# A change to a kernel

A Trainium2 kernel in raw Bass. Each change is traced through the code before it is run; then its result is given, and at the end why.

## The inputs

From the reference program:

~~~python
D_MODEL = 2048
BATCH = 1
SEQ = 256
DEPTH = 2
EPS = 1e-6
NEG_INF = -1e30
HEAD_DIM_A = 64
N_Q_HEADS_A = (D_MODEL // 2) // HEAD_DIM_A
N_KV_HEADS_A = N_Q_HEADS_A // 8
Q_PER_KV_A = N_Q_HEADS_A // N_KV_HEADS_A
WIDTH_A = N_Q_HEADS_A * HEAD_DIM_A
KV_WIDTH_A = N_KV_HEADS_A * HEAD_DIM_A
WINDOW = 128
CHUNK_B = 128
WIDTH_B = D_MODEL // 2
N_GROUPS_B = 8
GROUP_B = WIDTH_B // N_GROUPS_B
HEAD_K_C = 128
HEAD_V_C = 128
WIDTH_C = D_MODEL // 2
N_HEADS_C = WIDTH_C // HEAD_V_C
KEY_WIDTH_C = N_HEADS_C * HEAD_K_C
WIDTH_D = D_MODEL // 2
N_HEADS_D = 4
KEY_WIDTH_D = WIDTH_D // 2
HEAD_K_D = KEY_WIDTH_D // N_HEADS_D
HEAD_V_D = WIDTH_D // N_HEADS_D
GATE_RANK_D = 16
GATE_LOGIT_NORM_D = 16.0
LA_CHUNK = 64
PLE_DIM = 256
N_EVEN = (DEPTH + 1) // 2
N_ODD = DEPTH // 2
EVEN_SPLITS = (WIDTH_A, KV_WIDTH_A, KV_WIDTH_A, WIDTH_A, WIDTH_B, WIDTH_B, WIDTH_B)
IN_EVEN = sum(EVEN_SPLITS)
IN_ODD = sum(ODD_SPLITS)
MIX_EVEN = WIDTH_A + WIDTH_B
MIX_ODD = WIDTH_C + WIDTH_D
def setup_inputs(seed: int = 0) -> dict:
    key = jax.random.key(seed)
    ks = jax.random.split(key, 24)
    f32 = jnp.float32
    nrm = lambda k, shape, scale: jax.random.normal(k, shape, f32) * scale
    gain = lambda k, shape: 1.0 + 0.02 * jax.random.normal(k, shape, f32)
    return {
        'x': nrm(ks[0], (BATCH, SEQ, D_MODEL), 1.0),
        'p': nrm(ks[1], (DEPTH, BATCH, SEQ, PLE_DIM), 1.0),
        'norm_mix': gain(ks[2], (DEPTH, D_MODEL)),
        'w_in_even': nrm(ks[3], (N_EVEN, D_MODEL, IN_EVEN), D_MODEL ** -0.5),
        'sinks_a': nrm(ks[4], (N_EVEN, N_Q_HEADS_A), 0.5),
        'vnorm_b': gain(ks[5], (N_EVEN, WIDTH_B)),
        'w_spatial_b': nrm(ks[6], (N_EVEN, N_GROUPS_B, CHUNK_B, CHUNK_B), CHUNK_B ** -0.5),
        'b_spatial_b': 1.0 + nrm(ks[7], (N_EVEN, N_GROUPS_B, CHUNK_B), 0.02),
        'w_out_even': nrm(ks[8], (N_EVEN, MIX_EVEN, D_MODEL), MIX_EVEN ** -0.5),
        'w_in_odd': nrm(ks[9], (N_ODD, D_MODEL, IN_ODD), D_MODEL ** -0.5),
        'lower_bounds_c': nrm(ks[10], (DEPTH, KEY_WIDTH_C), 0.5),
        'onorm_c': gain(ks[11], (N_ODD, WIDTH_C)),
        'w_gate_up_d': nrm(ks[12], (N_ODD, GATE_RANK_D, KEY_WIDTH_D), GATE_RANK_D ** -0.5),
        'b_gate_d': nrm(ks[13], (N_ODD, KEY_WIDTH_D), 0.1),
        'onorm_d': gain(ks[14], (N_ODD, WIDTH_D)),
        'w_out_odd': nrm(ks[15], (N_ODD, MIX_ODD, D_MODEL), MIX_ODD ** -0.5),
        'w_ple_proj': nrm(ks[16], (DEPTH, PLE_DIM, D_MODEL), PLE_DIM ** -0.5),
        'ple_norm': gain(ks[17], (DEPTH, D_MODEL)),
        'ple_gate_norm': gain(ks[18], (DEPTH, D_MODEL)),
        'w_ple_gate': nrm(ks[19], (DEPTH, D_MODEL, D_MODEL), D_MODEL ** -0.5),
        'final_norm': gain(ks[20], (D_MODEL,)),
    }
def setup_inputs(seed=0):
    import zlib
    import numpy as np
    out = dict(_drawn_inputs(seed))
    spreads = {}
    factors = {'norm_mix': 2.688,
     'sinks_a': 35.23,
     'vnorm_b': 28.745,
     'b_spatial_b': 8.0,
     'onorm_c': 200.0,
     'b_gate_d': 4.55,
     'onorm_d': 200.0,
     'ple_norm': 93.127,
     'ple_gate_norm': 64.0,
     'final_norm': 23.783}
    for name, (base, spread) in spreads.items():
        noise = np.random.default_rng([zlib.crc32(name.encode()), seed]).standard_normal(out[name].shape)
        drawn = base * np.exp(spread * noise) if base else spread * noise
        out[name] = __import__('jax').numpy.asarray(drawn.astype(out[name].dtype))
    for name, factor in factors.items():
        out[name] = (out[name] * factor).astype(out[name].dtype)
    return out
~~~

## The kernel

This version passes the check below. Parts that the changes do not touch are left out, as marked.

~~~python
from contextlib import ExitStack
import concourse.bass as bass
from concourse import mybir
P = 128
F32 = mybir.dt.float32
F32R = mybir.dt.float32r
I32 = mybir.dt.int32
ALU = mybir.AluOpType
ACT = mybir.ActivationFunctionType
AX = mybir.AxisListType
EPS = 1e-6
NEG_INF = -1e30
D_MODEL = 2048
SEQ = 256
TILES = SEQ // P
KT = D_MODEL // P
COLS = 512
K_PER_SLOT = 2
SLOTS = KT // K_PER_SLOT
RING = 4
CHUNKS = D_MODEL // COLS
PLE = 256
HEADS_A, KV_A, HD_A = 16, 2, 64
GROUPS_B = 8
WIDTH_B = D_MODEL // 2
LEVELS = (128, 64, 32, 16, 8, 4, 2, 1)
SCALE_LA = float(P) ** -0.5
LN_LEAST = 2.0 ** -63
EVEN_IN = [(1024, 256), (0, 512), (512, 512)] + [(1280 + 512 * i, 512) for i in range(8)]
# ... lines 30 to 35 left out
C_MIX, C_GATE, C_ONORM = 0, 2 * KT, 4 * KT
C_BSP = C_ONORM + KT
C_LB = C_BSP + GROUPS_B
C_BG = C_LB + 16
N_ROWS = C_BG + 4
PLAN = ([("in0", i) for i in range(len(EVEN_IN))] + [("e0", i) for i in range(CHUNKS)]
        + [("out0", i) for i in range(CHUNKS)] + [("gate0", i) for i in range(CHUNKS)]
        + [("in1", i) for i in range(len(ODD_IN))]
        + [("e1", i) for i in range(CHUNKS)] + [("out1", i) for i in range(CHUNKS)]
        + [("gate1", i) for i in range(CHUNKS)])
NUMBER = {c: n for n, c in enumerate(PLAN)}
def slots_of(c):
    return 1 if c[0] in ("e0", "e1") else SLOTS
# ... lines 49 to 55 stand in the diff
M0_USES = ([f"S{u}" for u in range(len(UNITS))]
           + [f"A{n}{a}" for n in range(GROUPS_LA) for a in ["d0", "d1", *range(len(LEVELS))]] + [f"AV{i}" for i in (1, 3, 5, 7)])
M1_USES = [f"O{u}" for u in range(len(UNITS))] + [f"mix{i}" for i in range(4)] + ["up0", "up1"] + [f"AV{i}" for i in (0, 2, 4, 6)]
T_NO, M0_NO, M1_NO = ({u: i for i, u in enumerate(x)} for x in (T_USES, M0_USES, M1_USES))
SPLITS = {**{f"x{c}": (0, 4 * c, C_MIX + 4 * c) for c in range(CHUNKS)}, "p0": ("p", 0, None),
          "ya0": (1, 0, None), "ya1": (1, 4, None), "yb0": (1, 8, None), "yb1": (1, 12, None),
          **{f"out0{c}": (0, 4 * c, C_GATE + 4 * c) for c in range(CHUNKS)},
          **{f"gate0{c}": (1, 4 * c, C_MIX + KT + 4 * c) for c in range(CHUNKS)},
          "p1": ("p", 0, None), **{f"yo{c}": (0, 4 * c, C_ONORM + 4 * c) for c in range(CHUNKS)},
          **{f"out1{c}": (1, 4 * c, C_GATE + KT + 4 * c) for c in range(CHUNKS)}}
SPLIT_NO = {u: i for i, u in enumerate(["x0", "x1", "x2"] + [u for u in T_USES[1:] if u in SPLITS])}
STATS = [("X", 2, D_MODEL), ("V", 4, WIDTH_B), ("E0", 8, D_MODEL), ("H0", 8, D_MODEL), ("H1", 8, D_MODEL),
         ("E1", 8, D_MODEL), ("H2", 8, D_MODEL), ("H3", 8, D_MODEL)]
# ... lines 69 to 75 stand in the diff
    return SLOTS * (O_F[n] + 1) + 1
def av_place(i):
    return AT_AV + SLOTS * (i // 2) + 2 * (i % 2)
def av_heads(i):
    c = i // 2
    return (4, P, 4 * c) if c < 2 else (2, 2 * P, 8 + 2 * (c - 2))
def trunk(nc, x, p, norm_mix, w_in_even, sinks_a, vnorm_b, w_spatial_b, b_spatial_b, w_out_even,
          w_in_odd, lower_bounds_c, onorm_c, w_gate_up_d, b_gate_d, onorm_d, w_out_odd,
          w_ple_proj, ple_norm, ple_gate_norm, w_ple_gate, final_norm, out):
    with ExitStack() as ctx:
        def sb(name, shape, dt=F32):
            return ctx.enter_context(nc.sbuf_tensor(name, shape, dt))
        def sem(name):
            return ctx.enter_context(nc.semaphore(name))
        raw = sb("raw", [P, RING, K_PER_SLOT * COLS])
        whi = sb("whi", [P, RING, K_PER_SLOT * COLS], F32R)
        wlo = sb("wlo", [P, RING, K_PER_SLOT * COLS], F32R)
        h = sb("h", [P, TILES, D_MODEL])
# ... lines 94 to 98 left out
        ident = sb("ident", [P, P])
        ones = sb("ones", [P, P])
        cols = sb("cols", [P, N_ROWS])
# ... lines 102 to 127 left out
        rows = work[0:N_ROWS, 7680:7680 + P]
        level_buf = [flat(e)[:, 1024 * i:1024 * (i + 1)] for i in range(4)]
        wsp = part(11776, GROUPS_B, P)
# ... lines 131 to 140 left out
        O = part(11776, TILES, D_MODEL)
        pin1 = part(0, TILES, PLE)
        sgate = [part(5120 + 1024 * i, TILES, COLS) for i in range(2)]
        gbc = work[:, 13824:15872]
        ms = small[:, 0:64].rearrange("p (r t c) -> p r t c", r=8, t=2)
# ... lines 146 to 151 left out
        nmax, dsink, esink, psumr, rinv = (heads_of(136 + 32 * i, HEADS_A) for i in range(5))
        oms, ovar, orstd = (heads_of(296 + 24 * i, 12) for i in range(3))
        lb_max, lb_a, lb_b, lb_sum, lb, omlb = (small[:, 368 + 8 * i:376 + 8 * i] for i in range(6))
        acc = [[ctx.enter_context(nc.psum_tensor(f"acc{a}{t}", [P, COLS], F32)) for t in range(2)] for a in range(2)]
        T = [ctx.enter_context(nc.psum_tensor(f"T{i}", [P, COLS], F32)) for i in range(2)]
        M0 = ctx.enter_context(nc.psum_tensor("M0", [P, COLS], F32))
        M1 = ctx.enter_context(nc.psum_tensor("M1", [P, COLS], F32))
# ... lines 159 to 169 stand in the diff
            sem(n) for n in ("cols_full", "cols_made", "spatial_masked", "lb_shifted", "lb_exps"))
        squares, mean_made, rstd_made = sem("squares"), sem("mean_made"), sem("rstd_made")
        kpad_made, scores_shifted, probs_made, ga_made, y_gated, v_normed = (
            sem(n) for n in ("kpad_made", "scores_shifted", "probs_made", "ga_made", "y_gated", "v_normed"))
        sig_made, f_made, ln_made, abs_made, lv_sub, lv_exp, lv_mul, o_squares, o_rstd = (
            sem(n) for n in ("sig_made", "f_made", "ln_made", "abs_made", "lv_sub", "lv_exp", "lv_mul",
                             "o_squares", "o_rstd"))
        e_scaled, h_gated, h_gained = sem("e_scaled"), sem("h_gated"), sem("h_gained")
        normed = [sem("normed0"), sem("normed1")]
        dve_step, act_step, pool_step = sem("dve_step"), sem("act_step"), sem("pool_step")
        def source(c, s):
# ... lines 181 to 189 left out
            r0 = s * K_PER_SLOT * P
            return w[r0:r0 + K_PER_SLOT * P, c0:c0 + n].rearrange("(k p) n -> p k n", p=P)
        def slot_view(ring, c, s):
            n = EVEN_IN[c[1]][1] if c[0] == "in0" else ODD_IN[c[1]][1] if c[0] == "in1" else COLS
            r = (FIRST_SLOT[c] + s) % RING
            return ring[:, r, 0:K_PER_SLOT * n].rearrange("p (k n) -> p k n", n=n)
# ... lines 196 to 199 left out
        def wait_use(eng, s, table, name):
            eng.wait_ge(s, table[name] + 1)
        def wait_rstd(eng, name):
            eng.wait_ge(rstd_made, STAT_NO[name] + 1)
        banks = {"x1": (M0, M1), "x2": acc[1]}
        def av_bank(i):
            return (M1, m1_full, m1_read, M1_NO) if i % 2 == 0 else (M0, m0_full, m0_read, M0_NO)
        def level_views(a, m):
            return a.rearrange("p (b z m) -> p b z m", z=2, m=m)
# ... lines 209 to 230 stand in the diff
            sp.dma_start(vgain, vnorm_b[0].partition_broadcast(P)).then_inc(vgain_in, 16)
            weights(PLAN[0], RING)
            for c in PLAN[1:]:
                weights(c)
                if c == ("out0", 0):
                    wait_use(sp, m1_read, M1_NO, "mix3")
                    sp.dma_start(gbc, ple_norm[0].partition_broadcast(P)).then_inc(gain_in, 16)
                    sp.dma_start(upw[:], w_gate_up_d[0]).then_inc(up_in, 16)
                    wait_use(sp, t_full, T_NO, "ya1")
                    sp.dma_start(pin1, p[1, 0].rearrange("(t p) d -> p t d", p=P)).then_inc(p_in, 16)
                if c == ("out1", 0):
                    wait_use(sp, t_full, T_NO, "yo3")
                    sp.dma_start(gbc, ple_norm[1].partition_broadcast(P)).then_inc(gain_in, 16)
                if c == ("gate1", 0):
                    sp.wait_ge(e_scaled, 2 * CHUNKS)
                    sp.dma_start(gbc, final_norm.partition_broadcast(P)).then_inc(gain_in, 16)
            for half in range(2):
                for t in range(TILES):
                    sp.wait_ge(normed[t], half + 1)
                    cs = slice(half * 1024, (half + 1) * 1024)
                    sp.dma_start(out[0, t * P:(t + 1) * P, cs], e[:, t, cs]).then_inc(stored, 16)
            sp.wait_ge(stored, 16 * 2 * TILES)
        @block.tensor
        def _(pe):
            def take_T(name):
                if T_NO[name]:
                    pe.wait_ge(t_read, T_NO[name])
            def turn(name, src):
                B = banks.get(name, T)
                if B is T:
                    take_T(name)
                for k in range(4):
                    for t in range(TILES):
# ... lines 264 to 269 stand in the diff
                for k in range(PLE // P):
                    for t in range(TILES):
                        last = nc.tensor.transpose(T[0][:, k * SEQ + t * P:k * SEQ + (t + 1) * P],
                                                   src[:, t, k * P:(k + 1) * P], ident[:])
                last.then_inc(t_full, 1)
            def slot(c, s, hi, lo):
# ... lines 276 to 279 left out
                for k in range(k_n):
                    first, final = s == 0 and k == 0, s == slots_of(c) - 1 and k == k_n - 1
                    for t in range(TILES):
                        o = acc[NUMBER[c] % 2][t][:, 0:w]
                        xh, xl = (b[:, K_PER_SLOT * s + k, t * P:(t + 1) * P] for b in (hi, lo))
                        nc.tensor.matmul(o, xh, wl[:, k, :], start=first, stop=False)
                        nc.tensor.matmul(o, xl, wh[:, k, :], start=False, stop=False)
                        last = nc.tensor.matmul(o, xh, wh[:, k, :], start=False, stop=final)
                last.then_inc(slot_used, 1)
            def chunk(c, buf, late=None, between=lambda s: None):
                if NUMBER[c] >= 2:
                    wait_read(pe, PLAN[NUMBER[c] - 2])
# ... lines 292 to 297 stand in the diff
                wait_use(pe, t_read, T_NO, f"p{layer}")
                for i in range(CHUNKS):
                    wait_read(pe, PLAN[NUMBER[(f"e{layer}", i)] - 2])
                    slot((f"e{layer}", i), 0, phi, plo)
            def scores(u):
                b, heads = UNITS[u]
                if u == 0:
                    wait_use(pe, t_read, T_NO, "q1")
# ... lines 306 to 312 left out
            def turn_probs(u):
                pe.wait_ge(probs_made, u + 1)
                take_T(f"P{u}")
                for i in range(4):
                    last = nc.tensor.transpose(T[0][:, i * P:(i + 1) * P], Pm[:, u % 2, i * P:(i + 1) * P], ident[:])
                last.then_inc(t_full, 1)
            def values(u):
                b, heads = UNITS[u]
                wait_use(pe, t_read, T_NO, f"P{u}")
                if u:
                    wait_use(pe, m1_read, M1_NO, f"O{u - 1}")
                for i, hd in enumerate(heads):
                    v0 = P + (hd // 8) * HD_A
                    for j in range(b + 1):
                        q = (i * (b + 1) + j) * P
                        last = nc.tensor.matmul(M1[:, i * HD_A:(i + 1) * HD_A], PT[:, u % 2, q:q + P],
                                                kv[:, j, v0:v0 + HD_A], start=(j == 0), stop=(j == b))
                last.then_inc(m1_full, 1)
            def mix(i):
                t, half = i // 2, i % 2
                pe.wait_ge(m1_read, M1_NO[f"mix{i}"])
                for g in range(4 * half, 4 * half + 4):
                    last = nc.tensor.matmul(M1[:, (g % 4) * P:(g % 4 + 1) * P], wT[:, g, :],
                                            v_b[:, t, g * P:(g + 1) * P], start=True, stop=True)
# ... lines 337 to 342 stand in the diff
                    pe.wait_ge(wsp_in, 16)
                    take_T("wsp")
                    for g in range(GROUPS_B):
                        last = nc.tensor.transpose(T[g // 4][:, (g % 4) * P:(g % 4 + 1) * P], wsp[:, g, :], ident[:])
                    last.then_inc(t_full, 1)
                if at == AT_K:
                    pe.wait_ge(kpad_made, 1)
                    take_T("k")
                    for g in range(KV_A):
                        for z in range(2):
                            for t in range(TILES):
                                last = nc.tensor.transpose(T[g][:, z * SEQ + t * P:z * SEQ + (t + 1) * P],
                                                           kpad[:, t, g, z, :], ident[:])
                    last.then_inc(t_full, 1)
                for c in range(2):
                    if at == AT_Q + SLOTS * c:
                        wait_read(pe, ("in0", E_Q + c))
                        turn(f"q{c}", qo[:, :, c * COLS:(c + 1) * COLS])
                for u in range(len(UNITS)):
# ... lines 362 to 371 left out
                for m in range(4):
                    if at == AT_MIX + m:
                        if m == 0:
                            pe.wait_ge(v_normed, TILES)
# ... lines 376 to 380 left out
            def level(n, i):
                m, X = LEVELS[i], level_buf[i % 4]
# ... lines 383 to 419 left out
            def odd(i, s):
                at = SLOTS * i + s
                if at == 2:
                    pe.wait_ge(h_gated, CHUNKS)
# ... lines 424 to 426 left out
                for n in range(GROUPS_LA):
                    b = group_start(n)
                    if at == b + G_F:
                        wait_read(pe, ("in1", O_F[n]))
                        turn(f"f{n}", zf)
                        if n == 2:
                            pe.wait_ge(up_in, 16)
# ... lines 434 to 448 left out
                if at == AT_GLR:
                    wait_read(pe, ("in1", O_GLR))
                    take_T("glr")
                    for t in range(TILES):
                        last = nc.tensor.transpose(T[0][0:GLR, t * P:(t + 1) * P], glr[:, t, :], ident[:])
                    last.then_inc(t_full, 1)
# ... lines 455 to 457 left out
                for c in range(2):
                    if at == AT_YO + SLOTS * c:
                        turn_o(c)
            def turn_out(layer, c):
                wait_read(pe, (f"out{layer}", c))
                turn(f"out{layer}{c}", h[:, :, c * COLS:(c + 1) * COLS])
            def turn_gate(c):
# ... lines 465 to 476 stand in the diff
            pe.wait_ge(y_gated, 4)
            turn("yb1", u_b[:, :, COLS:2 * COLS])
            for c in range(CHUNKS):
                chunk(("out0", c), 1, late=None if c else "yb1",
                      between=lambda s: turn_out(0, c - 1) if c and s == 2 else None)
            for c in range(CHUNKS):
# ... lines 483 to 490 left out
            for c in range(CHUNKS):
                chunk(("out1", c), 0, late=None if c else "yo3",
                      between=lambda s: turn_out(1, c - 1) if c and s == 2 else turn_o(3) if c == 0 and s == 3 else None)
            for c in range(CHUNKS):
# ... lines 495 to 497 left out
        def _(act):
            steps = [0]
            sq_n, o_sq_n = [0], [0]
            def link(ins):
                steps[0] += 1
                ins.then_inc(act_step, 1)
                act.wait_ge(act_step, steps[0])
            def split_w(c, s):
                n = FIRST_SLOT[c] + s
                act.wait_ge(landed[n % RING], 16 * (n // RING + 1))
                if n >= RING:
                    act.wait_ge(slot_used, n - RING + 1)
                nc.scalar.activation(slot_view(whi, c, s), slot_view(raw, c, s), ACT.Copy).then_inc(hi_made, 1)
            def split_T(name):
                buf, k0, gain = SPLITS[name]
                B = banks.get(name, T)
                if B is T:
                    wait_use(act, t_full, T_NO, name)
                else:
                    act.wait_ge(x_turned, ["x1", "x2"].index(name) + 1)
                if gain is None:
                    hi = phi if buf == "p" else bhi[buf]
                    for i in range(1 if buf == "p" else 2):
                        last = nc.scalar.activation(hi[:, k0 + 2 * i:k0 + 2 * i + 2, :].rearrange("p a b -> p (a b)"),
                                                    T[i][:], ACT.Copy)
                else:
                    if gain == C_MIX:
                        act.wait_ge(cols_made, 1)
                    for k in range(4):
                        last = nc.scalar.activation(bhi[buf][:, k0 + k, :], B[k // 2][:, (k % 2) * SEQ:(k % 2 + 1) * SEQ],
                                                    ACT.Copy, scale=cols[:, gain + k:gain + k + 1])
                last.then_inc(t_hi, 1)
            def square(src, dst):
                if sq_n[0]:
                    act.wait_ge(squares, sq_n[0])
# ... lines 533 to 535 left out
                nc.scalar.activation(junk[:, 0:src.shape[-1]], src, ACT.Square, accum_out=dst).then_inc(squares, 1)
            def square_chunk(src, stat, c):
                for t in range(TILES):
                    square(src[:, t, c * COLS:(c + 1) * COLS], ms[:, STAT_NO[stat], t, c:c + 1])
            def read_out(c, dst, func, stat):
                wait_chunk(act, c)
                wait_rstd(act, stat)
                for t in range(TILES):
                    last = nc.scalar.activation(dst(t), acc[NUMBER[c] % 2][t][:, 0:dst(t).shape[-1]], func,
                                                scale=rstd[:, STAT_NO[stat], t:t + 1])
                last.then_inc(acc_read[NUMBER[c] % 2], 1)
            def softmax(u):
                b, heads = UNITS[u]
                act.wait_ge(scores_shifted, u + 1)
                nk = P * (b + 1)
                for i, hd in enumerate(heads):
                    s = Pm[:, u % 2, i * nk:(i + 1) * nk]
                    nc.scalar.activation(s, s, ACT.Exp, bias=nmax[:, b, hd:hd + 1], accum_out=psumr[:, b, hd:hd + 1])
                hs = slice(heads[0], heads[-1] + 1)
# ... lines 555 to 560 stand in the diff
                    act.wait_ge(lb_shifted, 1)
                    nc.scalar.activation(small[:, 376:392], small[:, 376:392], ACT.Exp).then_inc(lb_exps, 1)
                if s == 1 and i:
                    c = i - 1
                    if c == E_KV:
                        read_out(("in0", c), lambda t: kv[:, t, :], ACT.Copy, "X")
                    for first, dst, func in ((E_Q, qo, ACT.Copy), (E_GA, ga, ACT.Copy), (E_U, u_b, ACT.Gelu),
                                             (E_VB, v_b, ACT.Gelu)):
                        if first <= c < first + 2:
                            o = (c - first) * COLS
                            read_out(("in0", c), lambda t: dst[:, t, o:o + COLS], func, "X")
                    if c == E_GB:
                        read_out(("in0", c), lambda t: sg0[:, t, :], ACT.Silu, "X")
                if at == AT_K + 2:
                    wait_use(act, t_full, T_NO, "k")
                    for g in range(KV_A):
                        last = nc.scalar.activation(kT[:, g].rearrange("p z n -> p (z n)"), T[g][:], ACT.Copy)
                    last.then_inc(t_read, 1)
                for c in range(2):
                    if at == AT_Q + SLOTS * c + 2:
                        wait_use(act, t_full, T_NO, f"q{c}")
# ... lines 582 to 584 left out
                        last.then_inc(t_read, 1)
                for u in range(len(UNITS)):
                    if at == AT_SCORES + 2 * u + 2:
                        softmax(u)
                    if at == AT_TURN + 2 * u + 2:
                        wait_use(act, t_full, T_NO, f"P{u}")
                        if u >= 2:
                            wait_use(act, m1_full, M1_NO, f"O{u - 2}")
                        nc.scalar.activation(PT[:, u % 2, :], T[0][:], ACT.Copy).then_inc(t_read, 1)
# ... lines 594 to 617 left out
            def square_gate(layer, c):
                act.wait_ge(h_gated, CHUNKS * layer + c + 1)
                square_chunk(h, f"H{2 * layer + 1}", c)
            def odd(i, s):
# ... lines 622 to 632 left out
                if at == AT_GLR + 2:
                    wait_use(act, t_full, T_NO, "glr")
                    nc.scalar.activation(glrT[:], T[0][0:GLR, 0:SEQ], ACT.Copy).then_inc(t_read, 1)
                for n in range(GROUPS_LA):
                    b = group_start(n)
                    if at == b + G_F + 2 and n < 2:
                        wait_use(act, t_full, T_NO, f"f{n}")
                        for j in range(2):
                            last = nc.scalar.activation(lv[:, 0, j * COLS:(j + 1) * COLS], T[j][:], ACT.Sigmoid)
                        last.then_inc(t_read, 1)
# ... lines 643 to 645 left out
                    if at == b + G_F + 2 and n == 2:
                        wait_use(act, t_full, T_NO, "f2")
# ... lines 648 to 650 left out
                        last.then_inc(t_read, 1)
# ... lines 652 to 661 left out
                    if at == b + G_Q + 2:
                        wait_use(act, t_full, T_NO, f"g{n}")
# ... lines 664 to 668 left out
                        last.then_inc(t_read, 1)
                    for j in range(len(LEVELS)):
                        if at == b + G_LEVEL + 2 * j - 3:
                            act.wait_ge(lv_sub, n * len(LEVELS) + j + 1)
                            X = level_buf[j % 4]
                            if j == 0:
# ... lines 675 to 677 left out
                                nc.scalar.activation(level_views(X, P)[:, :, 1, :], gg[:, :, P:SEQ], ACT.Exp).then_inc(lv_exp, 1)
                            else:
                                nc.scalar.activation(X, X, ACT.Exp).then_inc(lv_exp, 1)
# ... lines 681 to 689 left out
            def square_o(j):
# ... lines 691 to 693 left out
                act.wait_ge(squares, sq_n[0])
                for k in range(n_heads):
# ... lines 696 to 698 left out
                    nc.scalar.activation(junk[:, 0:dv], bank[:, k * dv:(k + 1) * dv], ACT.Square,
                                         accum_out=oms[:, j % 2, first + k:first + k + 1]).then_inc(o_squares, 1)
            def read_odd(c):
# ... lines 702 to 716 left out
                if c in (O_Q[0], O_F[0]):
                    wait_use(act, t_full, T_NO, "p1")
                elif c in O_Q or c in O_F:
                    wait_use(act, t_full, T_NO, f"g{O_Q.index(c) - 1}" if c in O_Q else f"f{O_F.index(c) - 1}")
                elif c < O_V + 2:
                    wait_use(act, t_full, T_NO, ("g2", "f2")[c - O_V])
# ... lines 723 to 726 left out
            def embed_and_out(layer, last_of_in):
# ... lines 728 to 731 left out
                for c in range(CHUNKS):
                    for s in range(SLOTS):
# ... lines 734 to 739 left out
                        elif layer:
# ... lines 741 to 744 left out
                            if s == 5:
                                split_T("yo3")
                            if s in (3, 4, 6, 7):
                                read_embed(layer, (3, 4, 6, 7).index(s))
                        else:
                            if s == 2:
                                split_T("yb1")
                            if s >= 4:
                                read_embed(layer, s - 4)
            def gate_phase(layer):
                for c in range(CHUNKS):
                    for s in range(SLOTS):
                        split_w((f"gate{layer}", c), s)
                        if s == 1 and c == 0:
                            read_outproj(layer, 3)
                        if s == 4 and c == 0:
                            split_T(f"out{layer}3")
                        if s == 1 and c:
                            read_gate(layer, c - 1)
                        if s == 3 and c:
# ... lines 765 to 783 stand in the diff
                read_out(("in0", E_GB + 1), lambda t: sg0[:, t, :], ACT.Silu, "X")
            embed_and_out(0, last_gate_b)
            gate_phase(0)
            for i in range(len(ODD_IN)):
                for s in range(SLOTS):
                    split_w(("in1", i), s)
# ... lines 790 to 795 left out
            act.wait_ge(h_gained, TILES * CHUNKS)
            for half in range(2):
                o = e[:, 1, half * 1024:(half + 1) * 1024]
                nc.scalar.activation(o, o, ACT.Copy, scale=rstd[:, STAT_NO["H3"], 1:2]).then_inc(normed[1], 1)
        @block.vector
        def _(dve):
            steps = [0]
            def link(ins):
                steps[0] += 1
                ins.then_inc(dve_step, 1)
                dve.wait_ge(dve_step, steps[0])
            def split_w(c, s):
                n = FIRST_SLOT[c] + s
                dve.wait_ge(hi_made, n + 1)
                if n >= RING:
                    dve.wait_ge(slot_used, n - RING + 1)
                nc.vector.tensor_tensor(slot_view(wlo, c, s), slot_view(raw, c, s), slot_view(whi, c, s).bitcast(F32),
                                        ALU.subtract).then_inc(lo_made, 1)
            def split_T(name):
                buf, k0, gain = SPLITS[name]
                dve.wait_ge(t_hi, SPLIT_NO[name] + 1)
                B = banks.get(name, T)
                hi, lo = (phi, plo) if buf == "p" else (bhi[buf], blo[buf])
                if gain is None:
                    for i in range(1 if buf == "p" else 2):
                        ks = slice(k0 + 2 * i, k0 + 2 * i + 2)
                        last = nc.vector.tensor_tensor(flat(lo[:, ks, :]), T[i][:], flat(hi[:, ks, :]).bitcast(F32),
                                                       ALU.subtract)
                else:
                    for k in range(4):
                        last = nc.vector.scalar_tensor_tensor(
# ... lines 827 to 834 stand in the diff
                nc.vector.tensor_reduce(mean[:, i, :], ms[:, i], AX.X, ALU.add).then_inc(mean_made, 1)
            def shift_scores(u):
                b, heads = UNITS[u]
                n, nk = len(heads), P * (b + 1)
                hs = slice(heads[0], heads[-1] + 1)
                wait_use(dve, m0_full, M0_NO, f"S{u}")
                if u >= 2:
                    wait_use(dve, t_full, T_NO, f"P{u - 2}")
# ... lines 843 to 847 left out
                link(nc.vector.tensor_reduce(nmax[:, b, hs], S, AX.X, ALU.max, negate=True))
                link(nc.vector.tensor_tensor(nmax[:, b, hs], nmax[:, b, hs], nsink[:, hs], ALU.min))
                nc.vector.tensor_tensor(dsink[:, b, hs], nmax[:, b, hs], nsink[:, hs], ALU.subtract).then_inc(scores_shifted, 1)
            def attention_out(u):
                b, heads = UNITS[u]
# ... lines 853 to 855 left out
                link(nc.vector.tensor_tensor(rinv[:, b, hs], psumr[:, b, hs], esink[:, b, hs], ALU.add))
                link(nc.vector.reciprocal(rinv[:, b, hs], rinv[:, b, hs]))
                wait_use(dve, m1_full, M1_NO, f"O{u}")
                o = qo[:, b, heads[0] * HD_A:(heads[-1] + 1) * HD_A].rearrange("p (n d) -> p n d", d=HD_A)
                nc.vector.tensor_tensor(o, M1[:, 0:n * HD_A].rearrange("p (n d) -> p n d", d=HD_A),
                                        rinv[:, b, hs].unsqueeze(2).to_broadcast([P, n, HD_A]), ALU.mult).then_inc(m1_read, 1)
            def gate_b(c):
                wait_read(dve, ("in0", E_GB + c))
                wait_use(dve, m1_read, M1_NO, "mix3")
                ub = u_b[:, :, c * COLS:(c + 1) * COLS]
# ... lines 866 to 871 stand in the diff
                    wait_use(dve, t_full, T_NO, "wsp")
                    for j in range(2):
                        last = nc.vector.tensor_copy(flat(wT[:, 4 * j:4 * j + 4, :]), T[j][:])
                    last.then_inc(t_read, 1)
                    dve.wait_ge(lb_exps, 1)
                    link(nc.vector.tensor_tensor(lb_sum, lb_a, lb_b, ALU.add))
                    link(nc.vector.reciprocal(lb_sum, lb_sum))
                    link(nc.vector.tensor_tensor(lb, lb_b, lb_sum, ALU.mult))
                    link(nc.vector.tensor_scalar(omlb, lb, -1.0, 1.0, ALU.mult, ALU.add))
                    dve.wait_ge(sink_in, 16)
                    link(nc.vector.tensor_scalar(nsink[:], nsink[:], -1.0, None, ALU.mult))
# ... lines 883 to 896 left out
                for c in range(2):
                    if at == AT_YA - 1 + c:
                        dve.wait_ge(ga_made, c + 1)
                        wait_use(dve, m1_read, M1_NO, f"O{len(UNITS) - 1}")
# ... lines 901 to 906 left out
                if at == AT_MIX - 1:
                    wait_rstd(dve, "V")
                    dve.wait_ge(vgain_in, 16)
# ... lines 910 to 939 left out
            def scale_embed(layer, i):
                if i == 0:
                    row_mean(f"E{layer}")
                    wait_rstd(dve, f"E{layer}")
                    dve.wait_ge(gain_in, 16 * (layer + 1))
# ... lines 945 to 959 left out
            def gain_h(i):
                if i == 0:
                    dve.wait_ge(gain_in, 48)
                dve.wait_ge(h_gated, CHUNKS + i + 1)
# ... lines 964 to 985 left out
            def exponents(n, i):
                m = LEVELS[i]
                g, X = level_views(flat(gg), m), level_views(level_buf[i % 4], m)
                ref = g[:, :, 0, m - 1:m].to_broadcast([P, g.shape[1], m])
                nc.vector.tensor_tensor(X[:, :, 0, :], ref, g[:, :, 0, :], ALU.subtract)
                nc.vector.tensor_tensor(X[:, :, 1, :], g[:, :, 1, :], ref, ALU.subtract).then_inc(lv_sub, 1)
# ... lines 992 to 1003 left out
            def odd(i, s):
# ... lines 1005 to 1012 left out
                for n in range(GROUPS_LA):
                    b = group_start(n)
                    if at == b + G_F + 2 and n < 2:
                        wait_use(dve, t_read, T_NO, f"f{n}")
# ... lines 1017 to 1057 left out
            def embed_and_out(layer, last_of_in):
# ... lines 1059 to 1064 left out
                for c in range(CHUNKS):
                    for s in range(SLOTS):
# ... lines 1067 to 1074 left out
                        else:
# ... lines 1076 to 1082 left out
                            if s == (5 if layer else 2):
                                split_T("yo3" if layer else "yb1")
                scale_embed(layer, 3)
            def gate_phase(layer):
                for c in range(CHUNKS):
                    for s in range(SLOTS):
                        split_w((f"gate{layer}", c), s)
                        if s == 1 and c == 0:
                            read_outproj(layer, 3)
                        if s == 4 and c == 0:
                            split_T(f"out{layer}3")
                            row_mean(f"H{2 * layer}")
                        if s == 2 and c:
                            apply_gate(layer, c - 1)
                        if s == 4 and c and layer == 0:
                            split_T(f"gate0{c - 1}")
            nc.vector.memset(small[:], 0.0).then_inc(small_zero, 1)
# ... lines 1100 to 1118 stand in the diff
            for i in range(len(ODD_IN)):
                for s in range(SLOTS):
                    split_w(("in1", i), s)
                    odd(i, s)
            embed_and_out(1, lambda: gate_o(5))
            gate_phase(1)
            apply_gate(1, 3)
            row_mean("H3")
            wait_rstd(dve, "H3")
            dve.wait_ge(h_gained, TILES * CHUNKS)
            for half in range(2):
                o = e[:, 0, half * 1024:(half + 1) * 1024]
                nc.vector.tensor_scalar(o, o, rstd[:, STAT_NO["H3"], 0:1], None, ALU.mult).then_inc(normed[0], 1)
        @block.gpsimd
        def _(pool):
            steps = [0]
            def link(ins):
                steps[0] += 1
                ins.then_inc(pool_step, 1)
                pool.wait_ge(pool_step, steps[0])
# ... lines 1139 to 1141 left out
            def root(name):
# ... lines 1143 to 1145 left out
                nc.gpsimd.tensor_tensor(rstd[:, i, :], var[:, i, :], mhalf[:, 0:TILES], ALU.pow).then_inc(rstd_made, 1)
            link(nc.gpsimd.memset(ident[:], 0.0))
            keep(ident[:], [[-1, P]], 0, 1, 1.0, ALU.not_equal).then_inc(ident_made, 1)
# ... lines 1149 to 1159 left out
            wait_use(pool, t_read, T_NO, "wsp")
# ... lines 1161 to 1164 left out
            wait_use(pool, t_full, T_NO, "yb1")
            nc.gpsimd.memset(ATd, 0.0).then_inc(scores_zero, 1)
            root("H1")
            for n in range(GROUPS_LA):
                for i, m in enumerate(LEVELS):
                    pool.wait_ge(lv_exp, n * len(LEVELS) + i + 1)
                    X, k, q = (level_views(a, m) for a in (level_buf[i % 4], flat(gk), flat(gq)))
                    nc.gpsimd.tensor_tensor(X[:, :, 0, :], X[:, :, 0, :], k[:, :, 0, :], ALU.mult)
                    nc.gpsimd.tensor_tensor(X[:, :, 1, :], X[:, :, 1, :], q[:, :, 1, :], ALU.mult).then_inc(lv_mul, 1)
# ... lines 1174 to 1197 left out
~~~

## The check

Each version is built for the chip and then run in the instruction-level simulator with its race detector on. The run must end, and the outputs must be finite and agree with the reference within bounds. A version can fail by a data race, a semaphore race, a deadlock, NaN or inf, wrong values, a read of memory that it has not written, or a refusal by the build. The simulator fills memory that was never written with NaN and refuses most reads of bytes that still belong to an earlier tile. The race detector takes semaphore waits and drains, with what follows from them, as order. Queue order serves between TensorE's matmuls and transposes, except in the row-tile case below; on another engine it does not order a compute instruction's write after an earlier compute instruction's read, whatever the distance. It also counts as data races, when nothing orders them, two engines on one PSUM bank and 32-partition quadrant, reads included; two matmuls from different row tiles of one tiling mode into one bank and quadrant; and two Pool instructions in which different Q7 cores both read or both write the same 16 partitions, the cores being counted from each operand's start partition. A wait on an engine's compute instruction covers its earlier compute instructions. Most reads of SBUF or PSUM bytes last written under another tensor's name are refused, padding included.

## Change 1, to the kernel above

~~~diff
--- before.py
+++ after.py
@@ -49,7 +49,7 @@
 FIRST_SLOT = {c: sum(slots_of(d) for d in PLAN[:n]) for n, c in enumerate(PLAN)}
 UNITS = ([(0, list(range(4 * u, 4 * u + 4))) for u in range(HEADS_A // 4)]
          + [(1, list(range(2 * u, 2 * u + 2))) for u in range(HEADS_A // 2)])
-T_USES = (["x0", "x3", "p0", "wsp", "k", "q0", "q1"] + [f"P{u}" for u in range(len(UNITS))]
+T_USES = (["x0", "x3", "cols", "k", "p0", "wsp", "q0", "q1"] + [f"P{u}" for u in range(len(UNITS))]
           + ["ya0", "ya1", "yb0", "yb1"] + [f"out0{c}" for c in range(CHUNKS)] + [f"gate0{c}" for c in range(CHUNKS)]
           + ["p1", "f0", "g0", "f1", "g1", "glr", "f2", "g2"] + [f"yo{c}" for c in range(CHUNKS)]
           + [f"out1{c}" for c in range(CHUNKS)])
@@ -69,7 +69,8 @@
 STAT_NO = {s[0]: i for i, s in enumerate(STATS)}
 AT_K, AT_Q, AT_SCORES, AT_TURN, AT_VALUES = 10, 18, 30, 33, 35
 AT_YA, AT_MIX, AT_YB = 62, 78, 85
-AT_P0, AT_SPATIAL = 2, 4
+SLOTS_PER_X = SLOTS // CHUNKS
+AT_COLS, AT_P0, AT_SPATIAL = 7, 12, 14
 AT_P1, AT_GLR, AT_AV, AT_YO = 5, 59, 99, 104
 G_F, G_Q, G_DIAG, G_LEVEL = 1, 4, 7, 10
 def group_start(n):
@@ -159,11 +160,11 @@
         landed = [sem(f"landed{i}") for i in range(RING)]
         hi_made, lo_made, slot_used = sem("hi_made"), sem("lo_made"), sem("slot_used")
         acc_read = [sem("acc_read0"), sem("acc_read1")]
-        t_full, t_read, t_hi, x_turned = sem("t_full"), sem("t_read"), sem("t_hi"), sem("x_turned")
+        t_full, t_read, t_hi, x_turned, x_split = (sem(n) for n in ("t_full", "t_read", "t_hi", "x_turned", "x_split"))
         m0_full, m0_read, m1_full, m1_read = sem("m0_full"), sem("m0_read"), sem("m1_full"), sem("m1_read")
         x_in = [sem(f"x_in{i}") for i in range(CHUNKS)]
-        rows_in, wsp_in, p_in, sink_in, vgain_in, up_in, gain_in, stored = (
-            sem(n) for n in ("rows_in", "wsp_in", "p_in", "sink_in", "vgain_in", "up_in", "gain_in", "stored"))
+        first_rows_in, rows_in, wsp_in, p_in, sink_in, vgain_in, up_in, gain_in, stored = (
+            sem(n) for n in ("first_rows_in", "rows_in", "wsp_in", "p_in", "sink_in", "vgain_in", "up_in", "gain_in", "stored"))
         small_zero, ident_made, masks_made, kpad_zero, scores_zero = (
             sem(n) for n in ("small_zero", "ident_made", "masks_made", "kpad_zero", "scores_zero"))
         cols_full, cols_made, spatial_masked, lb_shifted, lb_exps = (
@@ -209,22 +210,25 @@
         block = ctx.enter_context(nc.Block())
         @block.sync
         def _(sp):
-            row = 0
-            for v in (norm_mix.rearrange("a b -> (a b)"), ple_gate_norm.rearrange("a b -> (a b)"), onorm_c[0], onorm_d[0],
-                      b_spatial_b[0].rearrange("a b -> (a b)"), lower_bounds_c.rearrange("a b -> (a b)"), b_gate_d[0]):
+            def row_load(row, v, signal):
                 n = v.shape[0] // P
-                sp.dma_start(rows[row:row + n, :], v.rearrange("(r c) -> r c", c=P)).then_inc(rows_in, 16)
-                row += n
-            for c in range(CHUNKS):
-                sp.dma_start(h[:, :, c * COLS:(c + 1) * COLS],
-                             x[0, :, c * COLS:(c + 1) * COLS].rearrange("(t p) d -> p t d", p=P)).then_inc(x_in[c], 16)
+                sp.dma_start(rows[row:row + n, :], v.rearrange("(r c) -> r c", c=P)).then_inc(signal, 16)
+                return row + n
             def weights(c, first=0, end=SLOTS):
                 for s in range(first, min(end, slots_of(c))):
                     n = FIRST_SLOT[c] + s
                     if n >= RING:
                         sp.wait_ge(lo_made, n - RING + 1)
                     sp.dma_start(slot_view(raw, c, s), source(c, s)).then_inc(landed[n % RING], 16)
-            weights(PLAN[0], 0, RING)
+            row = row_load(0, norm_mix.rearrange("a b -> (a b)"), first_rows_in)
+            for c in range(CHUNKS):
+                sp.dma_start(h[:, :, c * COLS:(c + 1) * COLS],
+                             x[0, :, c * COLS:(c + 1) * COLS].rearrange("(t p) d -> p t d", p=P)).then_inc(x_in[c], 16)
+                if K_PER_SLOT * c < RING:
+                    weights(PLAN[0], K_PER_SLOT * c, K_PER_SLOT * (c + 1))
+            for v in (ple_gate_norm.rearrange("a b -> (a b)"), onorm_c[0], onorm_d[0],
+                      b_spatial_b[0].rearrange("a b -> (a b)"), lower_bounds_c.rearrange("a b -> (a b)"), b_gate_d[0]):
+                row = row_load(row, v, rows_in)
             sp.dma_start(pin0, p[0, 0].rearrange("(t p) d -> p t d", p=P)).then_inc(p_in, 16)
             sp.dma_start(wsp, w_spatial_b[0].rearrange("g t s -> t g s")).then_inc(wsp_in, 16)
             sp.dma_start(nsink[:], sinks_a[0].partition_broadcast(P)).then_inc(sink_in, 16)
@@ -264,6 +268,9 @@
                         last = nc.tensor.transpose(B[k // 2][:, (k % 2) * SEQ + t * P:(k % 2) * SEQ + (t + 1) * P],
                                                    src[:, t, k * P:(k + 1) * P], ident[:])
                 last.then_inc(t_full if B is T else x_turned, 1)
+            def turn_x(c):
+                pe.wait_ge(x_in[c], 16)
+                turn(f"x{c}", h[:, :, c * COLS:(c + 1) * COLS])
             def turn_p(name, src, loads):
                 pe.wait_ge(p_in, 16 * loads)
                 take_T(name)
@@ -292,6 +299,12 @@
                 for s in range(SLOTS):
                     if s == SLOTS - 2 and late:
                         wait_use(pe, t_read, T_NO, late)
+                    if c == PLAN[0] and s % SLOTS_PER_X == 0:
+                        k = s // SLOTS_PER_X
+                        if f"x{k}" in T_NO:
+                            wait_use(pe, t_read, T_NO, f"x{k}")
+                        else:
+                            pe.wait_ge(x_split, k)
                     slot(c, s, bhi[buf], blo[buf])
                     between(s)
             def embed(layer):
@@ -337,6 +350,12 @@
                 last.then_inc(m1_full, 1)
             def even(i, s):
                 at = SLOTS * i + s
+                if at < SLOTS - 2 * SLOTS_PER_X and (s + 1) % SLOTS_PER_X == 0:
+                    turn_x((s + 1) // SLOTS_PER_X + 1)
+                if at == AT_COLS:
+                    pe.wait_ge(rows_in, 16 * 6)
+                    take_T("cols")
+                    nc.tensor.transpose(T[0][:, 0:N_ROWS], rows, ident[0:N_ROWS, 0:N_ROWS]).then_inc(t_full, 1)
                 if at == AT_P0:
                     turn_p("p0", pin0, 1)
                 if at == AT_SPATIAL:
@@ -465,12 +484,11 @@
                 pe.wait_ge(h_gated, c + 1)
                 turn(f"gate0{c}", h[:, :, c * COLS:(c + 1) * COLS])
             pe.wait_ge(ident_made, 1)
-            pe.wait_ge(rows_in, 16 * 7)
-            nc.tensor.transpose(acc[0][0][:, 0:N_ROWS], rows, ident[0:N_ROWS, 0:N_ROWS]).then_inc(cols_full, 1)
-            for c in range(CHUNKS):
-                pe.wait_ge(x_in[c], 16)
-                turn(f"x{c}", h[:, :, c * COLS:(c + 1) * COLS])
-            wait_use(pe, t_read, T_NO, "x3")
+            pe.wait_ge(first_rows_in, 16)
+            nc.tensor.transpose(M1[:, 0:C_GATE], rows[0:C_GATE, :], ident[0:C_GATE, 0:C_GATE]).then_inc(cols_full, 1)
+            turn_x(0)
+            pe.wait_ge(cols_made, 1)
+            turn_x(1)
             for i in range(len(EVEN_IN)):
                 chunk(("in0", i), 0, between=lambda s: even(i, s))
             embed(0)
@@ -555,6 +573,13 @@
                 nc.scalar.activation(esink[:, b, hs], dsink[:, b, hs], ACT.Exp).then_inc(probs_made, 1)
             def even(i, s):
                 at = SLOTS * i + s
+                if at in (SLOTS - 1, SLOTS):
+                    if at == SLOTS - 1:
+                        act.wait_ge(small_zero, 1)
+                    t = at - SLOTS + 1
+                    nc.scalar.activation(e[:, t, :], h[:, t, :], ACT.Square,
+                                         accum_out=ms[:, STAT_NO["X"], t, 0:1]).then_inc(squares, 1)
+                    sq_n[0] += 1
                 if at == AT_P0 + 2:
                     split_T("p0")
                 if at == AT_SPATIAL + 2:
@@ -765,19 +790,11 @@
                             square_gate(layer, c - 1)
                         if s == 4 and c and layer == 0:
                             split_T(f"gate0{c - 1}")
-            for s in range(RING):
-                split_w(PLAN[0], s)
-            for c in range(CHUNKS):
-                split_T(f"x{c}")
-            act.wait_ge(small_zero, 1)
-            for t in range(TILES):
-                nc.scalar.activation(e[:, t, :], h[:, t, :], ACT.Square,
-                                     accum_out=ms[:, STAT_NO["X"], t, 0:1]).then_inc(squares, 1)
-                sq_n[0] += 1
             for i in range(len(EVEN_IN)):
                 for s in range(SLOTS):
-                    if i or s >= RING:
-                        split_w(("in0", i), s)
+                    if i == 0 and s % SLOTS_PER_X == 0:
+                        split_T(f"x{s // SLOTS_PER_X}")
+                    split_w(("in0", i), s)
                     even(i, s)
             def last_gate_b():
                 act.wait_ge(y_gated, 3)
@@ -827,8 +844,7 @@
                             out=lo[:, k0 + k, :], in0=B[k // 2][:, (k % 2) * SEQ:(k % 2 + 1) * SEQ],
                             scalar=cols[:, gain + k:gain + k + 1], in1=hi[:, k0 + k, :].bitcast(F32),
                             op0=ALU.mult, op1=ALU.subtract)
-                if B is T:
-                    last.then_inc(t_read, 1)
+                last.then_inc(t_read if B is T else x_split, 1)
             def row_mean(name):
                 i = STAT_NO[name]
                 dve.wait_ge(squares, sum(n for _, n, _ in STATS[:i + 1]))
@@ -866,6 +882,15 @@
                 nc.vector.tensor_tensor(ub, ub, sg0, ALU.mult).then_inc(y_gated, 1)
             def even(i, s):
                 at = SLOTS * i + s
+                if at == AT_COLS + 1:
+                    row_mean("X")
+                if at == AT_COLS + 2:
+                    wait_use(dve, t_full, T_NO, "cols")
+                    nc.vector.tensor_copy(cols[:, C_GATE:N_ROWS], T[0][:, C_GATE:N_ROWS]).then_inc(t_read, 1)
+                    wait_use(dve, t_read, T_NO, "cols")
+                    link(nc.vector.tensor_tensor(lb_max, cols[:, C_LB:C_LB + 8], cols[:, C_LB + 8:C_LB + 16], ALU.max))
+                    nc.vector.tensor_tensor(lb_a, cols[:, C_LB:C_LB + 8], lb_max, ALU.subtract)
+                    nc.vector.tensor_tensor(lb_b, cols[:, C_LB + 8:C_LB + 16], lb_max, ALU.subtract).then_inc(lb_shifted, 1)
                 if at == AT_P0 + 2:
                     split_T("p0")
                 if at == AT_SPATIAL + 2:
@@ -1100,19 +1125,13 @@
             dve.wait_ge(small_zero, 1)
             link(nc.vector.memset(mhalf, -0.5))
             dve.wait_ge(cols_full, 1)
-            link(nc.vector.tensor_copy(cols[:], acc[0][0][:, 0:N_ROWS]))
-            link(nc.vector.tensor_tensor(lb_max, cols[:, C_LB:C_LB + 8], cols[:, C_LB + 8:C_LB + 16], ALU.max))
-            nc.vector.tensor_tensor(lb_a, cols[:, C_LB:C_LB + 8], lb_max, ALU.subtract).then_inc(cols_made, 1)
-            nc.vector.tensor_tensor(lb_b, cols[:, C_LB + 8:C_LB + 16], lb_max, ALU.subtract).then_inc(lb_shifted, 1)
-            for s in range(RING):
-                split_w(PLAN[0], s)
-            for c in range(CHUNKS):
-                split_T(f"x{c}")
-            row_mean("X")
+            nc.vector.tensor_copy(cols[:, 0:C_GATE], M1[:, 0:C_GATE]).then_inc(cols_made, 1)
+            dve.wait_ge(cols_made, 1)
             for i in range(len(EVEN_IN)):
                 for s in range(SLOTS):
-                    if i or s >= RING:
-                        split_w(("in0", i), s)
+                    if i == 0 and s % SLOTS_PER_X == 0:
+                        split_T(f"x{s // SLOTS_PER_X}")
+                    split_w(("in0", i), s)
                     even(i, s)
             embed_and_out(0, lambda: gate_b(1))
             gate_phase(0)
~~~

### Trace

1. Hunks in order.
- T_USES becomes x0, x3, cols, k, p0, wsp, q0 and so on.
- AT_COLS=7, AT_P0=12, AT_SPATIAL=14, and SLOTS_PER_X=8/4=2.
- `x_split` and `first_rows_in` are new.
- SP loads norm_mix first, interleaves x with weight slots 0-3, then loads six row vectors on `rows_in`.
- PE gets `turn_x`, per-slot waits in the first chunk, and the cols transpose into T[0] at 7. The first gains go through M1.
- ACT writes Square junk to `e` at 7 and 8.
- Splits of x move into the slot loop on ACT and DVE.
- DVE's `split_T` signals `x_split` for banks outside T.
- DVE copies the late cols at 9 and takes the mean at 8.

2. Row loads. norm_mix gives 4096/128=32 rows, which is C_GATE=32. The rest give 32, 8, 8, 8, 16 and 4, ending at 108. C_BSP=80, C_LB=88, C_BG=104, N_ROWS=108. Six loads match `rows_in, 16 * 6`, and `first_rows_in` has one load of 16. Each wait asks for the full total.

3. Weight slots. c=0 issues 0,1 and c=1 issues 2,3. c=2 fails `4 < RING`. Then `weights(PLAN[0], RING)` issues 4 to 7. Each slot is issued once and in order.

4. M1. PE transposes 32 rows into M1[:,0:32] and increments `cols_full`. DVE copies and increments `cols_made`. PE waits `cols_made` before `turn_x(1)` writes M0/M1. x0 goes to T meanwhile, another pair of banks. ACT's x0 split waits `cols_made` ahead of its later x splits, and DVE waits it itself. Columns 0 to 31 cover both layers' mix gains. Closed.

5. First chunk on PE. s=0 waits t_read>=1 (x0). After slot 1 comes `turn_x(2)` into acc[1]. s=2 waits x_split>=1. After slot 3 comes `turn_x(3)`, whose take_T waits t_read>=1. s=4 waits x_split>=2, s=6 waits t_read>=2. Slot s reads k-tiles 2s and 2s+1, so x0 serves slots 0 and 1, x1 serves 2 and 3, and so on. DVE's split waits t_hi, so the DVE signal also covers ACT's hi write. Chunk 1 writes acc[1] only after x_split>=2. M0 is next used by S0 at 30, after x_split>=1.

6. Is there a cycle? ACT at s=4 needs x_turned 2, issued by PE after slot 1. Slot 1 needs lo_made 2, which DVE reaches before its own x1 split. ACT at s=6 needs t_full 2, issued after slot 3. DVE's slot 3 precedes its x2 split. ACT's split_w(4) needs slot_used 1. No cycle.

7. T turns. The numbers are cols=2, k=3, p0=4, wsp=5, q0=6. cols is filled at 7 (t_read>=2) and read by DVE at 9. k is filled at 10 and read by ACT at 12. p0 is filled at 12 (t_read>=4) and read at 14. wsp is filled at 14 (>=5) and read at 16. q0 follows at 18. ACT at 12 needs slot_used 9, DVE at 14 needs 11; the ring is no obstacle. SPLIT_NO keeps x0, x1, x2, x3, p0, the order in which both engines split.

8. Late cols. DVE copies columns 32 to 107, then waits t_read>=3 before lb_max, and links lb_max before lb_a and lb_b. `lb_shifted` sits on lb_b, which covers lb_a. ACT's Exp at 16 waits it. Later ACT readers of gate gains follow through t_read 3, PE's take_T("k") and t_full. Closed.

9. Statistics. Square at 7 reads `h[:, 0, :]`, after the x3 split has seen t_full 2, hence all four loads. DVE's row_mean at 8 waits squares>=2. ACT's slot 8 needs slot_used 5. read_out at 9 waits rstd X.

10. What overlaps `rows`? The old PE read all 108 rows before any x turn, so the old Square into `e`, after `split_T("x3")`, was ordered behind it. Now the 108-row read is after slot 7, `rows` being work[0:108, 7680:7808]. ACT's Square at 7 waits landed, slot_used>=4 and small_zero. None of these covers the transpose after slot 7. If `e` shares those bytes, this is an unordered write against PE's read.

11. Where is `e`? Its definition is left out, so space is the only printed evidence. raw, whi and wlo take 49152 B, h 16384, two hi and two lo buffers of 16x256 fp32 65536, phi and plo 4096. `work` reaches 15872 floats, 63488 B. Together 198656 B. A separate `e` of 16384 B gives 215040 B, above the roughly 208 KiB (212992 B) that the Trainium skill's SBUF page gives as usable. The hidden shapes are inferred from their slices, but `e` most likely lies inside `work`.

12. Which part of it? `sgate` holds 5120-7168 and is used with `e`; `gbc` holds 13824-15872; pin1 holds 0-512; `O` holds 11776-15872 while level_buf, which is `e`, is live. That leaves 512-5120 or 7168-11776 for 4096 floats. 11776-4096=7680 is exactly the start of `rows`, and wsp, loaded early, starts at 11776. This fits `e` at 7680, though 1024-5120 is not excluded by a printed line.

13. The other newly exposed writer is kv's read_out at 9. It waits for chunk 0's matmuls, which precede the cols transpose on PE, so it does not cover that read. kv's place is left out. The Pool memsets' places and waits are left out too.

14. Weighing. Semaphore counts, T turns, banks and progress all close. The open place is the longer life of `rows` against Square's junk in `e`. The space sum and the 7680/11776 boundary point to a shared region, and no wait orders the pair. With that overlap the race detector would meet ACT's write against PE's read, on every schedule. Without it the version should pass. The forecast leans to a data race, with real doubt because the placement line is not printed.

Verdict before the run: it fails with a data race (chance of passing: 45 in 100).

### Result

The version passed the check.

## Why change 1 passed

A near version failed with a semaphore race:

~~~text
SemaphoreRace: SP (I-61) increments semaphore 122:rows_in from 16 to 32 and is not ordered after PE (I-773)'s wait for it >= 16, which can be met by SP (I-52) (incremented it to 16) and also by this update: on hardware the wait may pass after either.
~~~

From that version to this one:

~~~diff
--- before.py
+++ after.py
@@ -164,6 +164,6 @@
         m0_full, m0_read, m1_full, m1_read = sem("m0_full"), sem("m0_read"), sem("m1_full"), sem("m1_read")
         x_in = [sem(f"x_in{i}") for i in range(CHUNKS)]
-        rows_in, wsp_in, p_in, sink_in, vgain_in, up_in, gain_in, stored = (
-            sem(n) for n in ("rows_in", "wsp_in", "p_in", "sink_in", "vgain_in", "up_in", "gain_in", "stored"))
+        first_rows_in, rows_in, wsp_in, p_in, sink_in, vgain_in, up_in, gain_in, stored = (
+            sem(n) for n in ("first_rows_in", "rows_in", "wsp_in", "p_in", "sink_in", "vgain_in", "up_in", "gain_in", "stored"))
         small_zero, ident_made, masks_made, kpad_zero, scores_zero = (
             sem(n) for n in ("small_zero", "ident_made", "masks_made", "kpad_zero", "scores_zero"))
@@ -211,7 +211,7 @@
         @block.sync
         def _(sp):
-            def row_load(row, v):
+            def row_load(row, v, signal):
                 n = v.shape[0] // P
-                sp.dma_start(rows[row:row + n, :], v.rearrange("(r c) -> r c", c=P)).then_inc(rows_in, 16)
+                sp.dma_start(rows[row:row + n, :], v.rearrange("(r c) -> r c", c=P)).then_inc(signal, 16)
                 return row + n
             def weights(c, first=0, end=SLOTS):
@@ -221,5 +221,5 @@
                         sp.wait_ge(lo_made, n - RING + 1)
                     sp.dma_start(slot_view(raw, c, s), source(c, s)).then_inc(landed[n % RING], 16)
-            row = row_load(0, norm_mix.rearrange("a b -> (a b)"))
+            row = row_load(0, norm_mix.rearrange("a b -> (a b)"), first_rows_in)
             for c in range(CHUNKS):
                 sp.dma_start(h[:, :, c * COLS:(c + 1) * COLS],
@@ -229,5 +229,5 @@
             for v in (ple_gate_norm.rearrange("a b -> (a b)"), onorm_c[0], onorm_d[0],
                       b_spatial_b[0].rearrange("a b -> (a b)"), lower_bounds_c.rearrange("a b -> (a b)"), b_gate_d[0]):
-                row = row_load(row, v)
+                row = row_load(row, v, rows_in)
             sp.dma_start(pin0, p[0, 0].rearrange("(t p) d -> p t d", p=P)).then_inc(p_in, 16)
             sp.dma_start(wsp, w_spatial_b[0].rearrange("g t s -> t g s")).then_inc(wsp_in, 16)
@@ -354,5 +354,5 @@
                     turn_x((s + 1) // SLOTS_PER_X + 1)
                 if at == AT_COLS:
-                    pe.wait_ge(rows_in, 16 * 7)
+                    pe.wait_ge(rows_in, 16 * 6)
                     take_T("cols")
                     nc.tensor.transpose(T[0][:, 0:N_ROWS], rows, ident[0:N_ROWS, 0:N_ROWS]).then_inc(t_full, 1)
@@ -485,5 +485,5 @@
                 turn(f"gate0{c}", h[:, :, c * COLS:(c + 1) * COLS])
             pe.wait_ge(ident_made, 1)
-            pe.wait_ge(rows_in, 16)
+            pe.wait_ge(first_rows_in, 16)
             nc.tensor.transpose(M1[:, 0:C_GATE], rows[0:C_GATE, :], ident[0:C_GATE, 0:C_GATE]).then_inc(cols_full, 1)
             turn_x(0)
~~~

The change needs the 32 `norm_mix` rows before the other six row loads. The easiest break was that early wait. In the near version all seven loads incremented `rows_in`, and PE waited `pe.wait_ge(rows_in, 16)` before the M1 transpose. The message says SP (I-61), raising 16 to 32, is not ordered after PE (I-773)'s wait. I-52 is likely the `norm_mix` load and I-61 likely the next row load. Between them SP issues only x loads and weight slots 0 to 3, where `if n >= RING` is false, so SP waits for nothing.

Here `norm_mix` alone signals `first_rows_in`, and PE waits 16 on it. The six later loads signal `rows_in`, and PE waits for the full `16 * 6`. No later increment can meet either wait. The earlier kernel was protected by its single full wait, `16 * 7`.

The deciding rule is in the message: a wait that a later increment can also meet is a race when that increment is ordered neither after the wait nor after the increments that the wait counted. The Trainium skill's DMA page gives the hardware reason. A DMA's 16 arrives in parts, so increments of a second DMA in flight can fill the count before the first has landed. The near version could then transpose stale rows on a chip; not run there.

The trace in hindsight. The forecast was wrong. Step 12 placed `e` at work column 7680 from "11776-4096=7680 is exactly the start of `rows`", and step 14 built the data race on it. The same arithmetic fits another place: `sgate` starts at 5120, and 5120-4096=1024 lies above `pin1`, which ends at 512. Step 12 admitted that region but did not weigh it equally. No printed line puts `e` over `rows`. Step 10 is right that no printed wait orders Square at slot 7 with the transpose after PE's slot 7. The clean run therefore indicates that the two do not share bytes, and the passing version does not show that second fault.

Step 2 counted both semaphores correctly and noted that "Each wait asks for the full total". It did not say why that matters: an early wait for 16 on a shared semaphore would be the race. The separate name `first_rows_in` in the `norm_mix` load and PE's early row wait showed this risk closed before the run.

To carry over. When a change consumes the first of several DMAs early, check that its wait is on a semaphore that no later DMA increments unless it is ordered after that wait or after the first DMA's increment, and that the wait for the rest asks for their full total. A buffer overlap guessed from matching offsets should be tested against every placement that fits equally well.
